# A change to a kernel

A Trainium2 kernel in raw Bass. Each change is traced through the code before it is run; then its result is given, and at the end why.

## The inputs

From the reference program:

~~~python
D_MODEL = 1024
BATCH = 1
SEQ = 512
DEPTH = 2
GRID_W = 64
CTX_LEN = 256
Q_BLOCK = 128
EPS = 1e-6
ROPE_BASE = 10000.0
H_A = 8
Q_LORA = 384
KV_LORA = 256
NOPE_A = 64
ROPE_A = 32
V_A = 64
H_B = 4
DH_B = 64
V_B = 2 * DH_B
D_FF = 2816
CONV_W = 3
QKV_B = H_B * 2 * DH_B
IN_W = Q_LORA + KV_LORA + ROPE_A + 3 * QKV_B + 2 * D_MODEL
N_EVEN = (DEPTH + 1) // 2
N_ODD = DEPTH // 2
POOL_WINDOWS = (2, 4, 8, 16)
POOL_GROUPS = 4
POOL_WIDTH = D_MODEL // 2
POOL_GDIM = POOL_WIDTH // POOL_GROUPS
SGU_GROUPS = 4
SGU_WIDTH = D_MODEL // 2
SGU_GDIM = SGU_WIDTH // SGU_GROUPS
SGU_CHUNK = 128
EVEN_IN = POOL_WIDTH + 2 * SGU_WIDTH
EVEN_MIX = POOL_WIDTH + SGU_WIDTH
NSA_HEADS = 8
NSA_KV_GROUPS = 2
NSA_HPG = NSA_HEADS // NSA_KV_GROUPS
NSA_HEAD_DIM = 64
NSA_WIDTH = NSA_HEADS * NSA_HEAD_DIM
NSA_KV_WIDTH = NSA_KV_GROUPS * NSA_HEAD_DIM
CMP_BLOCK = 32
CMP_STRIDE = 16
CMP_HIDDEN = 128
SEL_BLOCK = 64
SEL_TOPK = 16
WINDOW = 512
FORCE_SCORE = 1.0e4
ROPE_THETA = 500000.0
def setup_inputs(seed=0):
    out = dict(first_inputs(seed))
    for name, value in second_inputs(seed + 1).items():
        if name != "x":
            out[name + "_2"] = value
    return out
def setup_inputs(seed=0):
    import zlib
    import numpy as np
    out = dict(_drawn_inputs(seed))
    spreads = {}
    factors = {'g_mix': 8.0,
     'g_ffn': 3.745,
     'g_q': 8.0,
     'g_kv': 8.0,
     'lam_q1': 7.201,
     'lam_k1': 8.0,
     'lam_q2': 6.692,
     'lam_k2': 7.873,
     'g_sub': 8.0,
     'conv_b': 8.0,
     'ev_sgu_ln_b_2': 6.504,
     'od_cmp_k_pos_2': 8.0}
    for name, (base, spread) in spreads.items():
        noise = np.random.default_rng([zlib.crc32(name.encode()), seed]).standard_normal(out[name].shape)
        drawn = base * np.exp(spread * noise) if base else spread * noise
        out[name] = __import__('jax').numpy.asarray(drawn.astype(out[name].dtype))
    for name, factor in factors.items():
        out[name] = (out[name] * factor).astype(out[name].dtype)
    return out
~~~

## The kernel

This version passes the check below. Parts that the changes do not touch are left out, as marked.

~~~python
import itertools
import math
from contextlib import ExitStack
import numpy as np
from concourse import mybir
P = 128
D = 1024
DC = D // P
N_LAT, N_CTX = 512, 256
N_TOK = N_LAT + N_CTX
CTX, LAT = (0, N_CTX), (N_CTX, N_TOK)
DEPTH = 2
# ... lines 13 to 24 left out
Z_GB = Z_GA + D
# ... lines 26 to 28 left out
TT = T2 // P
# ... lines 30 to 33 left out
NSA_ROPE, NSA_THETA = NSA_D // 4, 500000.0
RET_H, RET_D, RET_THETA = 4, 128, 10000.0
O_Q = 0
O_KC, O_VC, O_KS, O_VS, O_KW, O_VW = (512 + 128 * i for i in range(6))
O_GT = 512 + 768
O_RQ = O_GT + 3 * NSA_H
# ... lines 40 to 46 stand in the diff
F32 = mybir.dt.float32
I32 = mybir.dt.int32
F32R = mybir.dt.float32r
SLOT = 2048
N_SLOTS = 2
HALF_FC = FC // 2
# ... lines 53 to 56 left out
def blocks_of(name):
    def step(start, end, width):
        return [[(a, min(a + width, end))] for a in range(start, end, width)]
    if name == "w_ada":
        return step(0, 6 * D, 256)
    if name == "w_in":
# ... lines 63 to 66 left out
        return blocks + [[(Z_GA + a, Z_GA + a + P), (Z_GB + a, Z_GB + a + P)] for a in range(0, D, P)]
# ... lines 68 to 96 left out
    nk, at, out = ROWS[name] // P, 0, []
    for _ in range(LAYERS[name]):
# ... lines 99 to 108 left out
    at, out = 0, {}
# ... lines 110 to 113 left out
C1, NV1 = columns(VEC1)
# ... lines 115 to 123 left out
        self.sem, self.name, self.step, self.count, self.at = sem, name, step, 0, {}
# ... lines 125 to 128 left out
        self.at[key] = self.count
# ... lines 130 to 133 left out
    def wait_ge(self, signal, *key):
        if signal.known is None:
            return
        self.wait_count(signal.sem, signal.name, signal.known[key] * signal.step)
# ... lines 138 to 143 left out
        self.name, self.views, self.signals = name, views, signals
# ... lines 145 to 147 left out
    def take(self, queue, *key, place=None):
        i = self.n % len(self.views) if place is None else place
        self.n += place is None
        assert key not in self.where, (self.name, key)
        if self.held[i] is not None and self.given_back is not None:
            name, event = self.given_back[self.held[i]]
            queue.wait_ge(self.signals[name], *event)
        self.held[i] = key
        self.where[key] = i
        return self.views[i]
    def at(self, *key):
        return self.views[self.known[key] if self.known else 0]
    def back(self, key, signal, *event):
        self.given[key] = signal.name, event
        return signal(*event)
    def also(self, key, signal, *event):
        self.given[key] = signal.name, event
class Turns:
    def __init__(self, items):
        self.items, self.n = items, 0
    def next(self):
        self.n += 1
        return self.items[(self.n - 1) % len(self.items)]
class Layout:
    def __init__(self, arena, start, end):
        self.arena, self.at, self.end = arena, start, end
# ... lines 174 to 202 left out
        for half in range(2):
# ... lines 204 to 209 left out
        for half in range(2):
# ... lines 211 to 229 left out
def head_items(layer, engine):
# ... lines 231 to 233 left out
    first = {i: x for x, (i, c) in enumerate(slots) if c == 0}
# ... lines 235 to 256 left out
    start, at = [], 0
# ... lines 258 to 268 left out
        lo = scored.get(2 * per_head * (n - 1) - 1, -1) + 1 if n > 1 else 0
        hi = scored[2 * per_head * n] - 1
        for i, step in enumerate(steps):
            plan[lo + i * (hi - lo) // len(steps)]["pieces"].append(step)
    gates = [[] for _ in slots]
# ... lines 274 to 296 left out
        out.extend((what, y) for at, y in ob.get(what, ()) if at == x)
# ... lines 298 to 330 left out
def build(nc, dram, out, book):
    with ExitStack() as ctx:
# ... lines 333 to 335 left out
        ws = ctx.enter_context(nc.sbuf_tensor("split_weights", [P, N_SLOTS * 2 * SLOT], F32R))
        ws = ws[:, :].rearrange("p (i s n) -> p i s n", i=N_SLOTS, s=2)
# ... lines 338 to 350 left out
        psum = ctx.enter_context(nc.psum_tensor("psum", [P, 8 * BANK], F32))
        signals, rings = {}, []
        def signal(name, step=1):
            s = Signal(ctx.enter_context(nc.semaphore(name)), name, book, step)
            signals[name] = s
            return s
        def buffers(name, views):
            b = Buffers(name, views, book, signals)
            rings.append(b)
# ... lines 360 to 366 stand in the diff
            errands.append(what)
        product = signal("product")
        turned = signal("turned")
        copied = signal("copied")
        squared = signal("squared")
        logged = signal("logged")
        rooted = signal("rooted")
        h_hi = signal("h_hi")
# ... lines 375 to 381 left out
        h_lo = signal("h_lo")
        halves_sum = signal("halves_sum")
        w_lo = signal("w_lo")
        scaled = signal("scaled")
# ... lines 386 to 392 left out
        dotted = signal("ada_dotted")
        modded = signal("modded")
# ... lines 395 to 405 left out
        c_in, ident_in, wide_in, vec_in, lam_in, const_in = (
            load(n) for n in ("c", "ident", "wide", "vec", "lam", "const"))
        small_in = load("vec2")
        first_in = [load(f"first_{b}") for b in range(8)]
        x_in = {(c, s): load(f"x_{c}_{s[0]}") for s in (LAT, CTX) for c in (0, 4)}
# ... lines 411 to 419 left out
        raw = [common(SLOT) for _ in range(N_SLOTS)]
        ident, ones = common(P), common(P)
        stats = common(n_stat, 6)
        silu_c = common(DC, 2)
        eps_col, both_gain, both_eps = common(1), common(DC), common(1)
        wide_at = common.at
        wide = common(2, D)
# ... lines 427 to 429 left out
        rstd = rstd_all.rearrange("p (a b) -> p a b", a=2)
        vec2 = common(DEPTH, NV2)
        vecx = common(NV2X)
        vec = common(DEPTH, NV1)
# ... lines 434 to 436 left out
        X = lay(DC, N_TOK)
# ... lines 438 to 440 left out
        mods = [lay(6 * DC, 2) for _ in range(2)]
        gain = lay(2, DC, 2)
        lam_s = lay(DEPTH, 5)
        gsub_s = lay(DEPTH)
        region = lay.at
        assert region <= hid_at
        def h_part(k, a, b):
            return HS[:, 0, k, a:b], HS[:, 1, k, a:b]
# ... lines 449 to 453 left out
        def vc(l, name, j=0):
            return vec[:, l, C1[name][0] + j:C1[name][0] + j + 1]
        def mod(l, g, c, s):
            return mods[l][:, g * DC + c, s:s + 1]
# ... lines 458 to 481 left out
        def act_prepare():
# ... lines 483 to 488 left out
            if i >= N_SLOTS and book:
                act.wait_ge(product, *book["ended"][blocks[i - N_SLOTS]])
            act.wait_ge(raw_in[raw_slot(key)], *key)
            act.e.activation(ws[:, i % N_SLOTS, 0, 0:nk * w], raw_view(key), ACT.Copy).then_inc(*w_hi(*key))
        def dve_prepare():
# ... lines 494 to 499 left out
            i = block_no[key] % N_SLOTS
            dve.wait_ge(w_hi, *key)
            dve.e.tensor_tensor(ws[:, i, 1, 0:nk * w], raw_view(key), ws[:, i, 0, 0:nk * w].bitcast(F32),
                                ALU.subtract).then_inc(*w_lo(*key))
# ... lines 504 to 512 left out
        def mm(dst, pairs):
            n = len(pairs)
            for i, (a, b) in enumerate(pairs):
                ins = pe.e.matmul(dst, a, b, start=i == 0, stop=i == n - 1)
            return ins
        def mm3(dst, pairs, gates=()):
            n = len(pairs)
            for i, (a, b) in enumerate(pairs):
                if gates:
                    pe.wait_ge(*gates[i])
                pe.e.matmul(dst, a[0], b[0], start=i == 0, stop=False)
# ... lines 524 to 532 stand in the diff
                    a, b = pairs[k]
                    pe.e.matmul(dst, a[0], b[0], start=k == 0, stop=False)
                    pe.e.matmul(dst, a[0], b[1], start=False, stop=False)
                    last.append(pe.e.matmul(dst, a[1], b[0], start=False, stop=k == n - 1))
            return last
        ROOTS, SILU, SIGMOID, GELU = ("natural_log_exp_and_others", "silu_and_others", "sigmoid_and_others",
# ... lines 539 to 541 left out
        def act_square(site, s, c, view, **more):
            row = rows.take(act, site, s, c)[:, 0:view.shape[-1]]
            act.e.activation(row, view, ACT.Square, **more).then_inc(*squared(site, s, c))
        def pe_square(site, s, c, n, w, which):
            pe.wait_ge(squared, site, s, c)
            if c == 0:
                banks.take(pe, site, s, place=6 + which)
            ps = banks.views[6 + which]
            pe.e.matmul(ps[:, 0:w], ones, rows.at(site, s, c)[:, 0:w], start=c == 0, stop=c == n - 1).then_inc(
                *rows.back((site, s, c), product, "square", site, s, c))
        def act_square_summed(site, s, c, n, w, which, view, **more):
            if c == 0:
                act.e.activation(rstd[:, which, 0:w], view, ACT.Square, **more).then_inc(*squared(site, s, c))
            else:
                act_square(site, s, c, view, **more)
        def pool_square_summed(site, s, c, n, w, which):
            if 0 < c < n - 1:
                acc = rstd[:, which, 0:w]
# ... lines 560 to 562 left out
                pool.e.tensor_tensor(acc, acc, rows.at(site, s, c)[:, 0:w], ALU.add).then_inc(
                    *rows.back((site, s, c), pooled, site, s, c))
        def pe_square_summed(site, s, n, w, which):
            pe.wait_ge(pooled, site, s, n - 2)
            pe.wait_ge(squared, site, s, n - 1)
            ps = banks.take(pe, site, s, place=6 + which)
            pe.e.matmul(ps[:, 0:w], ones, rstd[:, which, 0:w], start=True, stop=False)
            pe.e.matmul(ps[:, 0:w], ones, rows.at(site, s, n - 1)[:, 0:w], start=False, stop=True).then_inc(
                *rows.back((site, s, n - 1), product, "square", site, s, n - 1))
        def act_log(site, s, n, w, which, width):
            act.wait_ge(product, "square", site, s, n - 1)
            act.e.activation(rstd[:, which, 0:w], banks.at(site, s)[:, 0:w], ACT.Ln, bias=eps_col,
                             scale=1.0 / width).then_inc(*banks.back((site, s), logged, site, s))
        def act_root(site, s, w, which):
            act.wait_ge(logged, site, s)
            act.e.activation(rstd[:, which, 0:w], rstd[:, which, 0:w], ACT.Exp, scale=-0.5).then_inc(*rooted(site, s))
        scratch = Layout(arena, region, arena_n)
        first_w = [scratch(SLOT) for _ in range(8)]
        junk = scratch(D)
# ... lines 582 to 584 left out
        lam_inits = [0.8 - 0.6 * math.exp(-0.3 * l) for l in range(DEPTH)]
        STREAMS = (LAT, CTX)
        def tokens_of(l):
            return slice(LAT[0] if l == DEPTH - 1 else 0, N_TOK)
        def mine(l):
            return STREAMS[:1] if l == DEPTH - 1 else STREAMS
# ... lines 591 to 660 stand in the diff
                        if before:
                            dve.wait_ge(dotted, *before)
                        before = ("first", b, j, s)
                        dve.e.tensor_tensor_reduce(
                            junk, first_w[b][:, j * D:(j + 1) * D], wide[:, s, :], 1.0, 0.0, ALU.mult, ALU.add,
                            mods[0][:, 2 * b + j, s:s + 1]).then_inc(*dotted(*before))
            dve.wait_ge(lam_in, "k")
# ... lines 668 to 687 stand in the diff
                    v = mods[l][:, g * DC:(g + 1) * DC, s]
                    a = C1["b_ada"][0] + g * DC
                    dve.e.tensor_tensor(v, v, vec[:, l, a:a + DC], ALU.add).then_inc(*modded("bias", l, g, s))
        def dve_gain(l, which, g, gname, streams):
            a = C1[gname][0]
            for s in range(streams):
                dve.wait_ge(modded, "bias", l, g, s)
                dve.e.scalar_tensor_tensor(
                    out=gain[:, which, :, s], in0=mods[l][:, g * DC:(g + 1) * DC, s], scalar=1.0,
                    in1=vec[:, l, a:a + DC], op0=ALU.add, op1=ALU.mult).then_inc(*modded("gain", l, which, s))
        mod_y = {which: buffers(f"mod_{which}", v) for which, v in
# ... lines 699 to 727 stand in the diff
        head_lay = Layout(arena, half_n0, arena_n)
        CQ = head_lay(2, Q_LORA // P, N_TOK, words=split_words)
        CKV = head_lay(2, KV_LORA // P, N_TOK, words=split_words)
        QH, KH = (head_lay(2, 2, N_TOK, words=split_words) for _ in range(2))
        wide_rows = Layout(arena, head_lay.at, arena_n)
        PR = head_lay(3, N_TOK)
        PT = [head_lay(2, 4 * P, words=split_words) for _ in range(2)]
        spare = Layout(arena, wide_at, wide_at + 2 * D)
# ... lines 736 to 739 left out
        KT = wide_rows(N_LAT)
# ... lines 741 to 751 left out
        GS = x_lay(4, N_LAT)
        kr, kr2 = slice(NOPE_A, NOPE_A + ROPE_A), slice(NOPE_A + ROPE_A, P)
        LATENTS = (("cq", CQF, CQ, ((0, 0, 2), (1, 2, 1)), "g_q"), ("ckv", CKVF, CKV, ((2, 0, 2),), "g_kv"))
        def latent_streams(l, name):
            return mine(l) if name == "cq" else STREAMS
        def pe_latents(l):
            for name, dst, _, parts, _ in LATENTS:
                n = dst.shape[1]
                squares = []
                for blk, m0, mn in parts:
                    w = pe_block("w_in", l, blk)
                    side = [(l, name, m, LAT) for m in range(mn)] if blk == 0 else []
# ... lines 764 to 770 stand in the diff
                        for i, s in enumerate(latent_streams(l, name)):
                            if (l, name, m0 + m, s) not in side:
                                ps = banks.take(pe, "latent", l, name, m0 + m, s, place=turn6.next())
                                mm3(ps[:, 0:s[1] - s[0]], [(w(k, m * P, (m + 1) * P), h_part(k, *s)) for k in range(DC)],
                                    h_gates(l, 0, s)).then_inc(*product("latent", l, name, m0 + m, s))
                            if len(squares) >= len(latent_streams(l, name)):
                                pe_square(*squares.pop(0))
                            squares.append(((name, l), s, m0 + m, n, s[1] - s[0], i))
                    pe_ends(("w_in", l, blk), "latent", l, name, m0 + mn - 1, latent_streams(l, name)[-1])
                for q in squares:
                    pe_square(*q)
            w = pe_block("w_in", l, 3)
            for s in STREAMS:
                ps = banks.take(pe, "kr", l, s, place=turn6.next())
                mm3(ps[:, 0:s[1] - s[0]], [(w(k, 0, P), h_part(k, *s)) for k in range(DC)]).then_inc(*product("kr", l, s))
            pe_ends(("w_in", l, 3), "kr", l, CTX)
        def act_latents(l):
            for name, dst, split, parts, _ in LATENTS:
                n = dst.shape[1]
                for blk, m0, mn in parts:
                    act_prepare()
                    for m in range(m0, m0 + mn):
                        for s in latent_streams(l, name):
                            act.wait_ge(product, "latent", l, name, m, s)
                            act.e.activation(dst[:, m, s[0]:s[1]], banks.at("latent", l, name, m, s)[:, 0:s[1] - s[0]],
                                             ACT.Copy).then_inc(
                                *banks.back(("latent", l, name, m, s), copied, name, l, m, s))
                            act.wait_ge(copied, name, l, m, s)
                            act_square((name, l), s, m, dst[:, m, s[0]:s[1]])
                for i, s in enumerate(latent_streams(l, name)):
                    act.wait_ge(*((h_lo, l, 0, CTX, DC - 1) if name == "cq" else (normed, "cq", l, 2, mine(l)[-1])))
# ... lines 802 to 811 left out
            act.wait_ge(product, "kr", l, CTX)
            act.e.activation(KRF[kr, CTX[0]:CTX[1]], banks.at("kr", l, CTX)[kr, 0:N_CTX], ACT.Copy,
                             scale=kc("scale_a")[kr, :]).then_inc(*banks.back(("kr", l, CTX), copied, "kr", l, CTX))
            act.wait_ge(roped, l, "kr")
            act.wait_ge(copied, "kr", l, CTX)
# ... lines 817 to 820 left out
            act.wait_ge(const_in)
            act.e.activation(rot_r, kc("rot_b"), ACT.Copy).then_inc(*w_half("rot_b", l))
        a_scale = float(np.float32((NOPE_A + ROPE_A) ** -0.5))
        def dve_latents(l):
            for name, dst, split, parts, gname in LATENTS:
# ... lines 826 to 828 left out
                for i, s in enumerate(latent_streams(l, name)):
                    dve.wait_ge(rooted, (name, l), s)
# ... lines 831 to 834 left out
                for s in latent_streams(l, name):
                    for m in range(n):
                        hi, lo = (split[:, j, m, s[0]:s[1]] for j in range(2))
                        dve.wait_ge(w_half, name, l, m, s)
                        dve.e.tensor_tensor(lo, dst[:, m, s[0]:s[1]], hi.bitcast(F32), ALU.subtract).then_inc(
# ... lines 840 to 849 left out
            dve.e.tensor_tensor(KRF[kr, lat], KRF[kr, lat], KT[kr, :], ALU.add).then_inc(*roped(l, "kr"))
            for b in range(2):
                for at in (kr, kr2):
                    dve.wait_ge(w_half, "kr", l, b, kr.start)
                    dve.e.scalar_tensor_tensor(out=KH[at, b, 1, :], in0=KRF[kr, :], scalar=1.0 / a_scale,
                                               in1=KH[kr, b, 0, :].bitcast(F32), op0=ALU.mult, op1=ALU.subtract).then_inc(
# ... lines 856 to 890 left out
        def pe_gate(l, m, s, g, w, place):
            n = s[1] - s[0]
            ps = banks.take(pe, "gate", l, m, s, g, place=place)
            mm3(ps[:, 0:n], [(w(k, g * P, (g + 1) * P), h_part(k, *s)) for k in range(DC)]).then_inc(
                *product("gate", l, m, s, g))
            pe_ends(("w_in", l, 6 + H_B + m), "gate", l, m, s, g)
        def pe_heads(l):
# ... lines 898 to 907 left out
            for item in head_items(l, "pe"):
# ... lines 909 to 931 left out
                elif what == "v_b":
# ... lines 933 to 936 left out
                    mm3(ps[:, 0:256], [(h_part(k, t * P, (t + 1) * P), w_v(k, 0, 256)) for k in range(DC)]).then_inc(
                        *product("v_b", l, b, t))
                    pe_ends(("w_in", l, 4 + b), "v_b", l, b, t)
                elif what == "b_qk":
# ... lines 941 to 944 left out
                    mm3(ps[:, 0:s[1] - s[0]], [(w_qk(k, g * P, (g + 1) * P), h_part(k, *s)) for k in range(DC)]).then_inc(
# ... lines 946 to 1006 left out
                elif what == "values":
# ... lines 1008 to 1019 left out
                    for x in range(2):
                        hi, lo = (pt[:, s, 256 * x:256 * x + 256] for s in range(2))
                        first, stop, kt = c == 0 and x == 0, last and x == 1, 2 * c + x
# ... lines 1023 to 1051 left out
        def act_heads(l):
# ... lines 1053 to 1055 left out
            for item in head_items(l, "act"):
# ... lines 1057 to 1158 left out
                elif what == "ob_root":
                    n, = at
                    for s in mine(l):
                        act.wait_ge(product, "ob", l, n, s)
                        act.e.activation(SQ_B[:, n % 2, s[0]:s[1]], banks.at("ob", l, n, s)[:, 0:s[1] - s[0]], ACT.Ln,
                                         bias=eps_col, scale=1.0 / P).then_inc(*banks.back(("ob", l, n, s), logged, "ob", l, n, s))
# ... lines 1165 to 1524 left out
        def pe_ffn(l):
            for half in range(2):
                for m in range(HALF_FC):
                    w = pe_block("w_up", l, half * HALF_FC + m)
                    side = [(l, half, m, LAT, g) for g in range(2)] if (half, m) == (0, 0) else []
                    dst_of = [banks.take(pe, "up", *key, place=turn6.next()) for key in side]
# ... lines 1531 to 1642 left out
        def act_roots(site, l):
            for i, s in enumerate(mine(l)):
                act_log((site, l), s, DC, s[1] - s[0], i, D)
            for i, s in enumerate(mine(l)):
                act_root((site, l), s, s[1] - s[0], i)
# ... lines 1648 to 1678 left out
        ALL = (0, T2)
# ... lines 1680 to 1776 left out
        def pe_side(keys, w, gates, x=None):
            dst_of = [banks.take(pe, *key, place=turn6.next()) for key in keys]
# ... lines 1779 to 1782 left out
        def pe_tokens_side(key, w, width, gates):
            dst_of = [banks.take(pe, *key, tt, place=turn6.next()) for tt in range(TT)]
# ... lines 1785 to 1796 left out
        def pe_out_linear(name, site):
            gates = [(h_lo, site, ALL, k) for k in range(DC)]
# ... lines 1799 to 2187 left out
        def pe_odd_keys(site):
            gates = pre_gates(site)
# ... lines 2190 to 2465 left out
        def nsa_order(engine):
            first = {u: n for n, (u, c) in enumerate(chunk_list) if c == 0}
# ... lines 2468 to 2562 left out
        def act_nsa():
            act_tables(ROOTS)
            for what, *at in nsa_order("act"):
# ... lines 2566 to 2577 left out
                elif what == "scores":
# ... lines 2579 to 2584 left out
                    for br in range(2):
                        act.e.activation(nsa_row(i, br), banks.at("nsa_s", i, br)[:, 0:nsa_row(i, br).shape[-1]], ACT.Exp,
                                         bias=st[:, br:br + 1], accum_out=st[:, 2 + br:3 + br]).then_inc(
# ... lines 2588 to 2725 left out
        def pe_retention():
            outs = []
            for what, h in RET_ORDER:
# ... lines 2729 to 2750 left out
                elif what == "mean":
                    ps = banks.take(pe, "ret_mean", h, place=turn6.next())
                    pe.wait_ge(copied, "ret_o", h)
# ... lines 2754 to 2759 left out
                elif what == "out":
# ... lines 2761 to 2764 left out
                    pe.wait_ge(h_lo, "od_y", ALL, k)
# ... lines 2766 to 2774 left out
        def act_retention():
            act_tables(SILU)
            for what, h in RET_ORDER:
                x = h % 2
                r = rstd[:, x, :]
                if what == "g":
# ... lines 2781 to 2783 left out
                    act.e.activation(RG[:, h, :], RG[:, h, :], ACT.Silu).then_inc(*copied("ret_g", h))
# ... lines 2785 to 2793 left out
                elif what == "log":
# ... lines 2795 to 2798 left out
                    act.e.activation(r, banks.at("ret_var", h), ACT.Ln, bias=eps5, scale=1.0 / P).then_inc(
                        *banks.back(("ret_var", h), logged, "ret", h))
                elif what == "root":
                    act.wait_ge(logged, "ret", h)
                    act.e.activation(r, r, ACT.Exp, scale=-0.5).then_inc(*rooted("ret", h))
                elif what == "split":
# ... lines 2805 to 2807 left out
                    act.e.activation(h2_part(k, *ALL)[0], OY[:, k, :], ACT.Copy).then_inc(*h_hi("od_y", ALL, k))
        def dve_retention():
            dve.wait_ge(dec_in)
            for what, h in RET_ORDER:
# ... lines 2812 to 2828 left out
                elif what == "mean":
                    dve.wait_ge(product, "ret_mean", h)
                    dve.e.scalar_tensor_tensor(out=RO[x], in0=banks.at("ret_mean", h), scalar=-1.0 / P, in1=RO[x],
                                               op0=ALU.mult, op1=ALU.add).then_inc(
                        *banks.back(("ret_mean", h), conv, "ret", h))
                elif what == "root":
                    dve.wait_ge(rooted, "ret", h)
# ... lines 2836 to 2838 left out
                    dve.wait_ge(copied, "ret_g", h)
                    dve.e.tensor_tensor(OY[:, 4 + h, :], r, RG[:, h, :], ALU.mult).then_inc(*normed("ret", h))
                elif what == "split":
                    hi, lo = h2_part(h, *ALL)
                    dve.wait_ge(h_hi, "od_y", ALL, h)
                    dve.e.tensor_tensor(lo, OY[:, h, :], hi.bitcast(F32), ALU.subtract).then_inc(*h_lo("od_y", ALL, h))
# ... lines 2845 to 2851 left out
        def sp_errand(what, *rest):
            if what == "raw":
# ... lines 2854 to 2857 left out
                if n >= N_SLOTS:
                    raw_free_waits(freed[n - N_SLOTS])
                slot = slots[key] = n if n < N_SLOTS else slots[freed[n - N_SLOTS]]
                _, nk, w = block_shape(*key)
                sp.e.dma_start(raw[slot][:, 0:nk * w], flat(*key)).then_inc(*raw_in[slot](*key))
# ... lines 2863 to 2874 left out
            elif what == "store_gate":
                l, m, s, g = rest
                j = gate_no(l, m, s, g)
                sp.wait_ge(copied, "gate", l, m, s, g)
                sp.e.dma_start(g_store[EARLY.index(m), :, g, s[0]:s[1]], GS[:, j % 4, 0:s[1] - s[0]]).then_inc(
                    *gate_out[j % 4](l, j))
            elif what == "load_gate":
# ... lines 2882 to 2891 left out
                sp.e.dma_start(PG[:, x:x + 2, 0:s[1] - s[0]], g_store[EARLY.index(m), :, :, s[0]:s[1]]).then_inc(
                    *gate_in[i % 2](l, m, s))
            elif what == "store_wide":
                sp.wait_ge(activated, "wide")
                sp.e.dma_start(wide_store, wide.rearrange("p a b -> p (a b)")).then_inc(*wide_out())
            elif what == "load_wide":
# ... lines 2898 to 2900 left out
                sp.e.dma_start(wide.rearrange("p a b -> p (a b)"), wide_store).then_inc(*wide_back(l))
            elif what == "ada":
                i, (l, b, j), last = rest
                if last:
                    sp.wait_ge(dotted, *last[0:3], last[3] - 1)
# ... lines 2906 to 2909 left out
                sp.e.dma_start(ADA[i], flat("w_ada", l, b)[:, j * D:(j + 1) * D]).then_inc(*ada_in[i](l, b, j))
            elif what == "load_o":
                l, k = rest
                first = sum(p["kind"] == "A" for p in pairs_of(mine(l)))
                for i in range(2):
                    sp.wait_ge(o_out[i], l, first - 2 + (first + i) % 2)
# ... lines 2916 to 2919 left out
            elif what == "store_x":
                sp.wait_ge(conv, "down", 0, 1, DC - 1, CTX)
                sp.e.dma_start(x_store.rearrange("p (c t) -> p c t", c=DC), X[:, :, LAT[0]:LAT[1]]).then_inc(*x_out())
            elif what == "load_x":
                l, = rest
                for s in mine(l):
                    sp.wait_ge(h_lo, ("merged", l), s, DC - 1)
                for s in mine(l):
                    for c in (0, 4):
                        src = dram["x_t"].rearrange("(c p) t -> p c t", p=P)[:, c:c + 4, s[0]:s[1]] if l == 0 else \
                            x_store.rearrange("p (c t) -> p c t", c=DC)[:, c:c + 4, :]
                        sp.e.dma_start(X[:, c:c + 4, s[0]:s[1]], src).then_inc(*x_back[c, s](l))
            elif what == "even":
                sp_even()
            elif what == "positions":
                sp.wait_ge(product, "ev_w_out", DC - 1)
                sp.e.dma_start(posf.bitcast(I32), dram["positions"]).then_inc(*pos_in())
            elif what == "odd":
                sp.wait_ge(h_lo, "mix_1", DC - 1)
                for kv in range(2):
                    sp.e.dma_start(W1[kv].rearrange("p j n -> p (j n)"), flat("cmp_w1", kv, 0)).then_inc(*cmp_in[kv]())
            elif what == "cmp_w2":
                sp.wait_ge(product, "square", "mix_1", ALL, DC - 1)
                sp.e.dma_start(W2, dram["cmp_w2"].rearrange("a p n -> p a n")).then_inc(*w2_in())
            elif what == "decay":
                sp.wait_ge(product, "nsa_o", len(NSA_PAIRS) - 1)
                sp.e.dma_start(DEC, dram["decay"].rearrange("p (h t) -> p h t", h=RET_H)).then_inc(*dec_in())
# ... lines 2947 to 2952 left out
        wide_store = nc.dram_tensor("wide_store", (P, 2 * D), F32).ap()
        x_store = nc.dram_tensor("x_store", (P, DC * N_LAT), F32).ap()
        def site_of(l):
            return ("x0", 0) if l == 0 else ("x2", 0)
        def vector_program():
            dve_setup()
# ... lines 2959 to 2967 stand in the diff
                dve_out(l)
                dve_modulate(l, 1, 3, ("x1", l))
                dve_ffn(l)
                if l == 0:
                    errand("store_x")
            errand("even")
            dve_both()
            for l in range(DEPTH):
# ... lines 2976 to 2985 left out
        def tensor_program():
            pe_setup()
            for l in range(DEPTH):
# ... lines 2989 to 2991 left out
                pe_out(l)
                pe_ffn(l)
            for l in range(DEPTH):
                (pe_even, pe_odd)[l](f"mix_{l}")
                pe_out_linear(("ev_w_out", "od_w_out")[l], ("ev_y", "od_y")[l])
# ... lines 2997 to 3005 stand in the diff
                act_out(l)
                act_modulate(l, 1, 3)
                act_ffn(l)
                if l < DEPTH - 1:
                    act_roots("x2", l)
            act_last(1)
            for l in range(DEPTH):
# ... lines 3013 to 3020 left out
        def pool_program():
            pool_setup()
            for l in range(DEPTH):
# ... lines 3024 to 3027 left out
            for l in range(DEPTH):
# ... lines 3029 to 3037 left out
        def sync_program():
# ... lines 3039 to 3041 left out
            sp.wait_ge(added, ("ffn", DEPTH - 1), DC - 1)
# ... lines 3043 to 3086 left out
        a, _ = cols[name]
# ... lines 3088 to 3110 left out
    half = NSA_ROPE // 2
# ... lines 3112 to 3193 left out
def kernel(**inputs):
# ... lines 3195 to 3198 left out
    for _ in range(2):
        nc = bacc.Bacc("TRN2", target_bir_lowering=False, num_devices=1,
                       dynamic_dma_scratch_size=64)
        dram = {n: nc.dram_tensor(n + "_dram", a.shape, mybir.dt.from_np(a.dtype), kind="ExternalInput").ap()
# ... lines 3203 to 3207 left out
~~~

## The check

Each version is built for the chip and then run in the instruction-level simulator with its race detector on. The run must end, and the outputs must be finite and agree with the reference within bounds. A version can fail by a data race, a semaphore race, a deadlock, NaN or inf, wrong values, a read of memory that it has not written, or a refusal by the build. The simulator fills memory that was never written with NaN and refuses most reads of bytes that still belong to an earlier tile.

## Change 1, to the kernel above

~~~diff
--- before.py
+++ after.py
@@ -40,7 +40,8 @@
 O_RK, O_RV, O_RG = O_RQ + 512, O_RQ + 1024, O_RQ + 1536
 assert SEL_TOPK >= T2 // SEL_BLOCK and WINDOW >= T2
 MASKED = -1.0e30
-ADA_ON_PE = (0, 2, 4)
+ADA_ON_PE = (0, 4, 5, 3, 7)
+ADA_ON_DVE = (1, 2, 6)
 ALU = mybir.AluOpType
 ACT = mybir.ActivationFunctionType
 AX = mybir.AxisListType
@@ -360,7 +361,7 @@
             return b
         pe, act, dve, pool, sp = (Queue() for _ in range(5))
         banks = buffers("bank", [psum[:, b * BANK:(b + 1) * BANK] for b in range(8)])
-        turn6 = Turns(list(range(6)))
+        turn6 = Turns([3, 4, 5, 0, 1, 2])
         gen = Turns([4, 5, 7])
         errands = []
         def errand(*what):
@@ -524,9 +525,11 @@
                 pe.e.matmul(dst, a[0], b[1], start=False, stop=False)
                 ins = pe.e.matmul(dst, a[1], b[0], start=False, stop=i == n - 1)
             return ins
-        def mm3_side(products, gates):
+        def mm3_side(products, gates, behind=None):
             n = len(gates)
             for k in range(n):
+                if behind and k:
+                    behind(k - 1)
                 pe.wait_ge(*gates[k])
                 last = []
                 for dst, pairs in products:
@@ -591,70 +594,107 @@
         def sp_setup():
             sp.e.dma_start(silu_c, dram["c_pair"].rearrange("(c p) t -> p c t", p=P)).then_inc(*c_in())
             sp.e.dma_start(ident, dram["ident"]).then_inc(*ident_in())
-            for b in range(8):
+            def ada(b):
                 at, nk, w = block_shape("w_ada", 0, b)
                 sp.e.dma_start(first_w[b], dram["w_ada"][at:at + P * nk * w].rearrange("(p n) -> p n", p=P)).then_inc(
                     *first_in[b]())
-                if b == 0:
-                    sp.e.dma_start(wide, dram["c_wide"]).then_inc(*wide_in())
-                if b == 5:
-                    x_src = dram["x_t"].rearrange("(c p) t -> p c t", p=P)
-                    for s in STREAMS:
-                        for c in (0, 4):
-                            sp.e.dma_start(X[:, c:c + 4, s[0]:s[1]], x_src[:, c:c + 4, s[0]:s[1]]).then_inc(
-                                *x_in[c, s]())
+            def x(s):
+                for c in (0, 4):
+                    sp.e.dma_start(X[:, c:c + 4, s[0]:s[1]], dram["x_t"].rearrange("(c p) t -> p c t", p=P)[
+                        :, c:c + 4, s[0]:s[1]]).then_inc(*x_in[c, s]())
+            ada(0)
+            sp.e.dma_start(wide, dram["c_wide"]).then_inc(*wide_in())
+            for b in (1, 4, 2, 5, 6):
+                ada(b)
+            x(LAT)
             sp.e.dma_start(vec, dram["vec1"].rearrange("l p n -> p l n")).then_inc(*vec_in())
             sp.e.dma_start(lam_q, dram["lam"][:, 0].rearrange("l p a n -> p l a n")).then_inc(*lam_in("q"))
             sp.e.dma_start(lam_k, dram["lam"][:, 1].rearrange("l p a n -> p l a n")).then_inc(*lam_in("k"))
+            sp_errand("raw")
+            ada(3)
+            ada(7)
+            x(CTX)
             sp.e.dma_start(const, dram["const1"]).then_inc(*const_in())
+            sp.e.dma_start(vecx, dram["vec2x"]).then_inc(*small_in("vecx"))
+            sp_errand("raw")
             sp.e.dma_start(vec2, dram["vec2"].rearrange("l p n -> p l n")).then_inc(*small_in("vec2"))
-            sp.e.dma_start(vecx, dram["vec2x"]).then_inc(*small_in("vecx"))
         def pool_setup():
             pool.e.memset(ones, 1.0).then_inc(*filled("ones"))
             pool.e.memset(eps_col, EPS).then_inc(*filled("eps"))
+        def ada_row(b):
+            return first_w[b][0:2, 0:2 * P]
+        def pe_ada(b):
+            w = first_w[b].rearrange("p (k n) -> p k n", k=DC)
+            ps = banks.take(pe, "ada", b, place=ADA_ON_PE.index(b) % 3)
+            pe.wait_ge(first_in[b])
+            mm(ps[0:2, 0:2 * P], [(silu_c[:, k, :], w[:, k, :]) for k in range(DC)]).then_inc(*product("ada", b))
+        def pe_ada_turn(b):
+            ps = banks.views[ADA_ON_PE.index(b) % 3]
+            pe.wait_ge(copied, "ada_row", b)
+            for j in range(2):
+                ins = pe.e.transpose(ps[:, 2 * (P + j):2 * (P + j) + 2], ada_row(b)[:, j * P:(j + 1) * P], ident[0:2, 0:2])
+            ins.then_inc(*turned("ada", b))
+        def act_ada(b):
+            act.wait_ge(product, "ada", b)
+            act.e.activation(ada_row(b), banks.at("ada", b)[0:2, 0:2 * P], ACT.Copy).then_inc(*copied("ada_row", b))
+            act.wait_ge(turned, "ada", b)
+            act.e.activation(mods[0][:, 2 * b:2 * b + 2, :],
+                             banks.at("ada", b)[:, 2 * P:2 * P + 4].rearrange("p (a b) -> p a b", b=2), ACT.Copy).then_inc(
+                *banks.back(("ada", b), copied, "ada", b))
         def pe_setup():
             pe.wait_ge(activated, "silu_c")
             pe.wait_ge(filled, "ones")
             pe.wait_ge(ident_in)
-            for b in ADA_ON_PE:
-                w = first_w[b].rearrange("p (k n) -> p k n", k=DC)
-                ps = banks.take(pe, "ada", b, place=turn6.next())
-                pe.wait_ge(first_in[b])
-                for j in range(2):
-                    ins = mm(ps[:, 2 * j:2 * j + 2],
-                             [(w[:, k, j * P:(j + 1) * P], silu_c[:, k, :]) for k in range(DC)])
-                ins.then_inc(*product("ada", b))
-            for i, s in enumerate(STREAMS):
-                for c in range(DC):
-                    pe_square(("x0", 0), s, c, DC, s[1] - s[0], i)
+            for b in ADA_ON_PE[0:3]:
+                pe_ada(b)
+                pe_ada_turn(b)
+            for c in range(DC):
+                pe_square(("x0", 0), LAT, c, DC, N_LAT, 0)
+            pe_ada(3)
+            pe_ada_turn(3)
+            pe_ada(7)
+        def pe_behind_first(k):
+            if k == 0:
+                pe_ada_turn(7)
+            else:
+                pe_square(("x0", 0), CTX, k - 1, DC, N_CTX, 1)
         def act_setup():
             act.wait_ge(c_in)
             act.e.activation(silu_c, silu_c, ACT.Silu).then_inc(*activated("silu_c"))
             act.wait_ge(wide_in)
             act.e.activation(wide, wide, ACT.Silu).then_inc(*activated("wide"))
             act_tables(ROOTS)
-            for b in ADA_ON_PE:
-                act.wait_ge(product, "ada", b)
-                act.e.activation(mods[0][:, 2 * b:2 * b + 2, :],
-                                 banks.at("ada", b)[:, 0:4].rearrange("p (a b) -> p a b", b=2), ACT.Copy).then_inc(
-                    *banks.back(("ada", b), copied, "ada", b))
+            for b in ADA_ON_PE[0:3]:
+                act_ada(b)
             act.wait_ge(filled, "eps")
-            for i, s in enumerate(STREAMS):
-                for c in range(DC):
-                    act.wait_ge(x_in[c // 4 * 4, s])
-                    act_square(("x0", 0), s, c, X[:, c, s[0]:s[1]])
+            for c in range(DC):
+                act.wait_ge(x_in[c // 4 * 4, LAT])
+                act_square(("x0", 0), LAT, c, X[:, c, LAT[0]:LAT[1]])
             act.wait_ge(dotted, "lam")
             act.e.activation(lam_s[:, :, 2:4], lam_s[:, :, 0:2], ACT.Exp).then_inc(*exped("lam"))
             act_prepare()
+            act_log(("x0", 0), LAT, DC, N_LAT, 0, D)
+            act_root(("x0", 0), LAT, N_LAT, 0)
+        def act_first_modulate():
+            for c in range(DC):
+                act_high(0, 0, 0, 0, LAT, c)
+                if c == 0:
+                    act_ada(3)
+                elif c == 2:
+                    act_ada(7)
+                if c:
+                    act.wait_ge(x_in[(c - 1) // 4 * 4, CTX])
+                    act_square(("x0", 0), CTX, c - 1, X[:, c - 1, CTX[0]:CTX[1]])
+            act_square(("x0", 0), CTX, DC - 1, X[:, DC - 1, CTX[0]:CTX[1]])
+            act_log(("x0", 0), CTX, DC, N_CTX, 1, D)
+            act_root(("x0", 0), CTX, N_CTX, 1)
+            for c in range(DC):
+                act_high(0, 0, 0, 1, CTX, c)
         def dve_setup():
-            for _ in range(N_SLOTS):
-                errand("raw")
             dve.wait_ge(activated, "wide")
             errand("store_wide")
             before = None
-            for b in range(8):
-                if b in ADA_ON_PE:
-                    continue
+            for b in ADA_ON_DVE:
                 dve.wait_ge(first_in[b])
                 for j in range(2):
                     for s in range(2):
@@ -668,20 +708,49 @@
             dve.e.tensor_tensor(lam_p, lam_q, lam_k, ALU.mult).then_inc(*modded("lam_p"))
             dve.wait_ge(modded, "lam_p")
             dve.e.tensor_reduce(lam_s[:, :, 0:2], lam_p, AX.X, ALU.add).then_inc(*dotted("lam"))
+            dve.wait_ge(vec_in)
+            for l in range(DEPTH):
+                dve.e.tensor_scalar(gsub_s[:, l:l + 1], vc(l, "g_sub"), (1.0 - lam_inits[l]), None, ALU.mult).then_inc(
+                    *modded("g_sub", l))
+            dve.wait_ge(copied, "ada", 5)
+            dve_first_gain(0, 0)
+            dve_first_gain(0, 1)
             dve.wait_ge(exped, "lam")
             for l in range(DEPTH):
                 dve.e.scalar_tensor_tensor(
                     out=lam_s[:, l, 4:5], in0=lam_s[:, l, 3:4], scalar=-lam_inits[l], in1=lam_s[:, l, 2:3],
                     op0=ALU.add, op1=ALU.subtract).then_inc(*modded("lam", l))
-            dve.wait_ge(vec_in)
-            for l in range(DEPTH):
-                dve.e.tensor_scalar(gsub_s[:, l:l + 1], vc(l, "g_sub"), (1.0 - lam_inits[l]), None, ALU.mult).then_inc(
-                    *modded("g_sub", l))
-            dve.wait_ge(copied, "ada", ADA_ON_PE[-1])
-            dve.wait_ge(small_in, "vecx")
-            dve.wait_ge(const_in)
-            dve.wait_ge(dotted, *before)
             dve_prepare()
+        def dve_first_gain(half, s):
+            at = half * DC // 2
+            for g in range(2):
+                v = mods[0][:, g * DC + at:g * DC + at + DC // 2, s]
+                a = C1["b_ada"][0] + g * DC + at
+                dve.e.tensor_tensor(v, v, vec[:, 0, a:a + DC // 2], ALU.add).then_inc(*modded("bias", 0, g, half, s))
+            dve.wait_ge(modded, "bias", 0, 1, half, s)
+            a = C1["g_mix"][0] + at
+            dve.e.scalar_tensor_tensor(
+                out=gain[:, 0, at:at + DC // 2, s], in0=v, scalar=1.0, in1=vec[:, 0, a:a + DC // 2],
+                op0=ALU.add, op1=ALU.mult).then_inc(*modded("gain", 0, 0, half, s))
+        def dve_first_modulate():
+            for i, s in enumerate(STREAMS):
+                n = s[1] - s[0]
+                if i:
+                    dve.wait_ge(const_in)
+                    dve.wait_ge(small_in, "vecx")
+                dve.wait_ge(rooted, ("x0", 0), s)
+                dve.wait_ge(modded, "gain", 0, 0, i, i)
+                for c in range(DC + 1):
+                    if i == 0 and c == DC // 2:
+                        dve.wait_ge(copied, "ada", 7)
+                        dve.wait_ge(dotted, "first", 6, 1, 1)
+                        dve_first_gain(1, 0)
+                        dve_first_gain(1, 1)
+                        dve.wait_ge(modded, "gain", 0, 0, 1, 1)
+                    if c < DC:
+                        dve_scale(0, 0, i, s, c)
+                    if c:
+                        dve_low(0, 0, 0, i, s, c - 1)
         def dve_mods(l, groups, streams):
             for g in groups:
                 for s in range(streams):
@@ -699,29 +768,35 @@
                  ((0, mod_rows), (1, [arena[:, ffn_rows_at + i * T2:ffn_rows_at + (i + 1) * T2] for i in range(2)]))}
         def dve_modulate(l, which, shift_group, site):
             for i, s in enumerate(STREAMS if which == 0 else mine(l)):
-                n = s[1] - s[0]
                 dve.wait_ge(rooted, site, s)
                 dve.wait_ge(modded, "gain", l, which, i)
                 for c in range(DC + 1):
                     if c < DC:
-                        y = mod_y[which].take(dve, l, s, c)[:, 0:n]
-                        dve.e.scalar_tensor_tensor(
-                            out=y, in0=X[:, c, s[0]:s[1]], scalar=gain[:, which, c, i:i + 1], in1=rstd[:, i, 0:n],
-                            op0=ALU.mult, op1=ALU.mult).then_inc(*scaled(l, which, s, c))
+                        dve_scale(l, which, i, s, c)
                     if c:
-                        hi, lo = h_part(c - 1, *s)
-                        y = mod_y[which].at(l, s, c - 1)[:, 0:n]
-                        dve.wait_ge(h_hi, l, which, s, c - 1)
-                        dve.e.scalar_tensor_tensor(
-                            out=lo, in0=y, scalar=mod(l, shift_group, c - 1, i), in1=hi.bitcast(F32), op0=ALU.add,
-                            op1=ALU.subtract).then_inc(*mod_y[which].back((l, s, c - 1), h_lo, l, which, s, c - 1))
+                        dve_low(l, which, shift_group, i, s, c - 1)
+        def dve_scale(l, which, i, s, c):
+            n = s[1] - s[0]
+            y = mod_y[which].take(dve, l, s, c)[:, 0:n]
+            dve.e.scalar_tensor_tensor(
+                out=y, in0=X[:, c, s[0]:s[1]], scalar=gain[:, which, c, i:i + 1], in1=rstd[:, i, 0:n],
+                op0=ALU.mult, op1=ALU.mult).then_inc(*scaled(l, which, s, c))
+        def dve_low(l, which, shift_group, i, s, c):
+            hi, lo = h_part(c, *s)
+            y = mod_y[which].at(l, s, c)[:, 0:s[1] - s[0]]
+            dve.wait_ge(h_hi, l, which, s, c)
+            dve.e.scalar_tensor_tensor(
+                out=lo, in0=y, scalar=mod(l, shift_group, c, i), in1=hi.bitcast(F32), op0=ALU.add,
+                op1=ALU.subtract).then_inc(*mod_y[which].back((l, s, c), h_lo, l, which, s, c))
         def act_modulate(l, which, shift_group):
             for i, s in enumerate(STREAMS if which == 0 else mine(l)):
                 for c in range(DC):
-                    hi, _ = h_part(c, *s)
-                    act.wait_ge(scaled, l, which, s, c)
-                    act.e.activation(hi, mod_y[which].at(l, s, c)[:, 0:s[1] - s[0]], ACT.Identity,
-                                     bias=mod(l, shift_group, c, i)).then_inc(*h_hi(l, which, s, c))
+                    act_high(l, which, shift_group, i, s, c)
+        def act_high(l, which, shift_group, i, s, c):
+            hi, _ = h_part(c, *s)
+            act.wait_ge(scaled, l, which, s, c)
+            act.e.activation(hi, mod_y[which].at(l, s, c)[:, 0:s[1] - s[0]], ACT.Identity,
+                             bias=mod(l, shift_group, c, i)).then_inc(*h_hi(l, which, s, c))
         def h_gates(l, which, s):
             return [(h_lo, l, which, s, c) for c in range(DC)]
         half_n0 = arena_n // 2
@@ -764,7 +839,10 @@
                     dst_of = [banks.take(pe, "latent", *key, place=turn6.next()) for key in side]
                     if side:
                         last = mm3_side([(ps, [(w(k, m * P, (m + 1) * P), h_part(k, *LAT)) for k in range(DC)])
-                                         for m, ps in enumerate(dst_of)], h_gates(l, 0, LAT))
+                                         for m, ps in enumerate(dst_of)], h_gates(l, 0, LAT), None if l else pe_behind_first)
+                        if l == 0:
+                            for c in (DC - 2, DC - 1):
+                                pe_square(("x0", 0), CTX, c, DC, N_CTX, 1)
                         for key, ins in zip(side, last):
                             ins.then_inc(*product("latent", *key))
                     for m in range(mn):
@@ -2959,9 +3037,11 @@
             for l in range(DEPTH):
                 if l:
                     dve.wait_ge(dotted, l, 7, 1, 1)
-                dve_mods(l, [0, 1], 2)
-                dve_gain(l, 0, 1, "g_mix", 2)
-                dve_modulate(l, 0, 0, site_of(l))
+                    dve_mods(l, [0, 1], 2)
+                    dve_gain(l, 0, 1, "g_mix", 2)
+                    dve_modulate(l, 0, 0, site_of(l))
+                else:
+                    dve_first_modulate()
                 dve_latents(l)
                 dve_heads(l)
                 dve_merge(l)
@@ -2997,9 +3077,11 @@
                 pe_glu(l, f"ffn_{l}")
         def scalar_program():
             act_setup()
-            act_roots("x0", 0)
             for l in range(DEPTH):
-                act_modulate(l, 0, 0)
+                if l:
+                    act_modulate(l, 0, 0)
+                else:
+                    act_first_modulate()
                 act_latents(l)
                 act_heads(l)
                 act_merge(l)
~~~

### Trace

1. Hunks in order.
 - Constants: `ADA_ON_PE` becomes (0, 4, 5, 3, 7), and `ADA_ON_DVE` (1, 2, 6) is new.
 - `turn6` now starts 3, 4, 5, 0, 1, 2.
 - `mm3_side` gains a `behind` hook.
 - `sp_setup`: reordered loads, two inline `sp_errand("raw")`, and `vecx` now loaded before `vec2`, both on `small_in`.
 - `pe_ada`, `pe_ada_turn`, `act_ada`: row products in banks 0 to 2, then transposes through `first_w[b][0:2, 0:256]`.
 - PE and ACT setup: CTX squares and ACT's copies of blocks 3 and 7 are interleaved with the first modulate.
 - `dve_setup`: gains in halves; the waits on `small_in`, `const_in` and `dotted` move into `dve_first_modulate`.
 - `dve_scale`, `dve_low`, `act_high`: split out of the modulate functions.
 - `pe_latents`: the hook for layer 0, then squares 6 and 7.
 - Programs: layer 0 calls the new functions.

2. Shapes of the new product. `mm(ps[0:2, 0:2 * P], [(silu_c[:, k, :], w[:, k, :]) ...])` has a stationary operand 128x2, a moving one 128x256 and output [2, 256]: 1 KiB in one bank. The transpose takes [2, 128] with `ident[0:2, 0:2]` and writes [128, 2] at columns 256:258 (j=0) and 258:260 (j=1). ACT reads 256:260 as (j, s), which matches `mods[0][:, 2b:2b+2, :]`. Fp32 is kept throughout. Nothing accumulates after the second start, so cleared bits do not matter. This closes.

3. Can ACT and PE collide in an ada bank, or on `first_w[b]`? ACT waits `product, "ada", b` before it copies the row over the weights, so all eight matmuls have read them. PE waits `copied, "ada_row", b` before transposing, ACT waits `turned` before reading, and block 3 re-takes bank 0 after `copied, "ada", 0`. Every access alternates behind a completion.

4. Banks after setup. Block 7 sits in bank 1. The side products for `cq` m=0 and 1 take banks 3 and 4, so the accumulations open during the hook are in 3 and 4, the transpose in 1, and the CTX squares in 7. The next takes are 5 and 0, then 1 and 2 for block 1. Taking 0 or 1 waits on `copied, "ada", 3` or `copied, "ada", 7`. No two open groups share a bank.

5. Does the interleaving deadlock? PE: squares LAT 0..7, `pe_ada(3)`, turn 3, `pe_ada(7)`, then k=0 waits `h_lo` 0. ACT: log and root LAT, high 0, `act_ada(3)`, high 1, square CTX 0, high 2, `act_ada(7)`. Turn 3 needs ACT's row copy after high 0, which needs only scaled 0. `act_ada(7)` needs `turned` 7, issued at k=1 behind `h_lo` 0. DVE has issued scale 0, scale 1, low 0 by then, and low 0 needs high 0 only. DVE stops at c=4 on `copied, "ada", 7`; before that it needs high 0 to 2, all ahead of `act_ada(7)` on ACT. No cycle here.

6. Middle and last trips. `behind(j)` runs at k=j+1 and squares CTX j-1: squares 0..5 at k=2..7, then 6 and 7 after the loop. ACT issues square c-1 after high c. Square m needing the row of square m-R waits for PE at k=m-R+2, behind gate m-R+1. High m-R+1 is already issued for any R of at least 1. The last case, square 7, needs PE no further than gate 7, after high 7. This closes for any ring size.

7. Are the halves of mods complete? Half 0 covers chunks 0..3 and 8..11, blocks 0, 1, 4, 5. `copied, "ada", 5` covers 0, 4 and 5, and block 1 is covered because each later dot waits on its predecessor. Half 1 covers 4..7 and 12..15, blocks 2, 3, 6, 7, with waits on `copied, "ada", 7` and `dotted, "first", 6, 1, 1`. Each gain waits the bias of group 1, and the final gain wait (half 1, stream 1) precedes scale 4. Values agree.

8. Inline raw errands: n=0 and 1 are below `N_SLOTS`, so no free wait is reached. The two removed `errand("raw")` calls are replaced one for one. The allocation of `HS` is left out, so overlap with `first_w[3]` and `first_w[7]` cannot be settled here.

9. Signals with more than one DMA. `lam_in` has "q" then "k", and DVE waits only "k", count 2, value 32: both full totals. `x_in` and `first_in` have one signal per load. `small_in = load("vec2")` is a single signal carrying two DMAs. `Signal` numbers its keys in call order, and `wait_ge` uses `signal.known[key] * signal.step`. A DMA's step is 16.

10. Before the change: `vec2` was issued first, count 1; `vecx` second, count 2. `dve.wait_ge(small_in, "vecx")` therefore asked for 32, the sum of both. After the change:
 `sp.e.dma_start(vecx, ...).then_inc(*small_in("vecx"))`
 `sp_errand("raw")`
 `sp.e.dma_start(vec2, ...).then_inc(*small_in("vec2"))`
 gives "vecx" count 1 and "vec2" count 2. The moved wait in `dve_first_modulate` now asks for 16.

11. Is the second DMA held until the first has finished or the waiter has passed? Between them SP issues only the raw load, which waits on nothing for n=1. DVE's wait sits after the whole LAT modulate, so both DMAs may be in flight when it is evaluated. The Trainium skill's DMA page says each participating engine posts its own +1, completion is not FIFO per issuing queue, and two in-flight DMAs on one semaphore can satisfy a wait before the first has landed. Ten increments from `vecx` and six from `vec2` reach 16 with `vecx` incomplete. Issue order on SP does not repair this.

12. A second consequence: the old 32 also proved that `vec2` had landed. A wait on key "vec2" is not among the printed lines, so whether its readers are still ordered is unknown. `const_in` is its own signal and is waited on before DVE's CTX modulate; ACT's `scale_a` read follows `h_lo` CTX, DC-1, so that one closes.

13. Weighing: banks, row ring, transposes and gain halves hold up. The fault met first is `dve.wait_ge(small_in, "vecx")` at 16, which increments from either of two unordered DMAs can meet. It follows from the printed issue order on any schedule. A data race on `vec2` or `vecx` is only a consequence. The forecast is that the race detector reports the semaphore `small_in`.

Verdict before the run: it fails with a semaphore race (chance of passing: 10 in 100).

### Result

The version failed with a data race.

~~~text
PsumBankConflict: PSUM bank conflict (core 0): Activation READ(psum) and the earlier PE WRITE(psum) both use PSUM bank 7, partitions 0-31, and nothing orders them: the earlier instruction is PE instruction #113 and engine Activation is only synchronized with PE instructions through #112.
Prior Instruction I-5704 :  PE Matmult wait:S[squared]>=15 out=[dt.float32@psum_set+3584:[[4096, 128], [1, 256]]] in=[dt.float32@arena_set+6462:[[36800, 128], [1, 256]], dt.float32@arena_set+4224:[[36800, 128], [1, 128]]] start_tensor_calc=False stop_tensor_calc=False tile_size=(128, 128) tile_position=(0, 0)  update:S[product]++1
Current Instruction I-24758 : ACT Activation wait:S[product]>=21 out=[dt.float32@arena_set+7998:[[36800, 128], [1, 256]]] in=[dt.float32@psum_set+3584:[[4096, 128], [1, 256]], dt.float32@arena_set+4404:[[36800, 128], [1, 1]], 0.0009765625, 0] func=ActivationFunctionType.Ln  update:S[logged]++1
~~~

## Trying a fix

The `Ln` (ACT) waits `product` >= 21; the earlier matmul (PE #113) waits `squared` >= 15, so it is CTX square 6. Keys are numbered by `then_inc` calls: ada 3, LAT squares 8, ada 2, CTX squares 0..5 reach 19; squares 6 and 7 get 20 and 21, the two latents 22 and 23. But the latents' instructions, in `last`, precede both squares, so they bring the semaphore to 21. The change's `if l == 0` lines stand before that `then_inc` loop. The repair must number the latents first: move the squares behind the loop. No other printed `then_inc` is late. A separate slip is mended: key `vecx` counts 16 while `vec2` is unordered; issuing `vec2` first makes it 32 for every waiter, and both stay before the raw load.

~~~diff
--- before.py
+++ after.py
@@ -616,7 +616,7 @@
             x(CTX)
             sp.e.dma_start(const, dram["const1"]).then_inc(*const_in())
+            sp.e.dma_start(vec2, dram["vec2"].rearrange("l p n -> p l n")).then_inc(*small_in("vec2"))
             sp.e.dma_start(vecx, dram["vec2x"]).then_inc(*small_in("vecx"))
             sp_errand("raw")
-            sp.e.dma_start(vec2, dram["vec2"].rearrange("l p n -> p l n")).then_inc(*small_in("vec2"))
         def pool_setup():
             pool.e.memset(ones, 1.0).then_inc(*filled("ones"))
@@ -841,9 +841,9 @@
                         last = mm3_side([(ps, [(w(k, m * P, (m + 1) * P), h_part(k, *LAT)) for k in range(DC)])
                                          for m, ps in enumerate(dst_of)], h_gates(l, 0, LAT), None if l else pe_behind_first)
+                        for key, ins in zip(side, last):
+                            ins.then_inc(*product("latent", *key))
                         if l == 0:
                             for c in (DC - 2, DC - 1):
                                 pe_square(("x0", 0), CTX, c, DC, N_CTX, 1)
-                        for key, ins in zip(side, last):
-                            ins.then_inc(*product("latent", *key))
                     for m in range(mn):
                         for i, s in enumerate(latent_streams(l, name)):
~~~

The latents become `product` 20 and 21, the last squares 22 and 23, in instruction order, so the CTX `Ln` waits for 23 and bank 7 is complete. ACT issues both squares before that wait, so no cycle arises. The `vecx` wait again covers both loads. No space total changes. The remaining risk is a hidden overlap of `HS` with `first_w[3]` or `first_w[7]`, which printed lines cannot settle; a pass is likely. Chance of passing: 82 in 100.

The patched version passed the check.

The run confirms the numbering repair; the patched version was not run on a chip. Moving the loop cures the fault and gives up no overlap. The `vec2` hunk was not tested alone. "for every waiter" goes too far: a wait on key `vec2` would ask for 16. "both stay before the raw load" is wrong too: `vec2` stood behind it, and that placing is given up.

## Why change 1 failed

`Signal` numbers an event when it is called (`self.at[key] = self.count`), while the semaphore rises in the order in which the instructions complete. The Trainium skill's TensorE page states that matmuls complete in program order. Before the change the squares stood in `pe_setup`, and nothing signalled `product` between the side matmuls and their `then_inc` loop.

The fault matters on a chip as well. ACT can read an unfinished sum, and the skill's PSUM page says a TensorE write with a ScalarE read on one bank and quadrant raises `PSUM_COLLISION`, with wrong data.

The trace in hindsight. Step 6 went wrong by omission: squares 6 and 7, "then 6 and 7 after the loop", were checked for ring slots only. Step 4 likewise checked which banks are taken but not the wait that guards bank 7. Step 9 held the key, that keys are numbered in call order, and applied it to DMAs only; applied to `product`, it would have shown the wait of `act_log` met two increments early.

Steps 9 to 11 reason soundly that `small_in` at 16 can be met by increments of two DMAs, but no run reported it. Step 13 is wrong that banks hold up and that the wait on `small_in` is the fault met first: the run reported bank 7. The verdict rightly expected a failure but named a semaphore race on `small_in`, while the run reported a data race on a PSUM bank. In the patched version "vecx" is again the later key, so its wait asks for the full 32.

To carry over. When a change inserts instructions that signal the same semaphore between an instruction's issue and the `then_inc` call that numbers its event, list the semaphore's events in both orders and compare each wait's value.
